# A change to a kernel

A Trainium2 kernel in Tile for eight cores. Each change is traced through the code before it is run; then its result is given, and at the end why.

## The inputs

From the reference program:

~~~python
D_MODEL = 1024
BATCH = 1
SEQ = 1024
DEPTH = 1
MEM_LEN = 256
EPS = 1e-6
SB_HEADS = 16
SB_HEAD_DIM = 64
SB_WIDTH = SB_HEADS * SB_HEAD_DIM
SB_BLOCK = 128
SSD_EXPAND = 2
SSD_INNER = SSD_EXPAND * D_MODEL
SSD_HEAD_DIM = 64
SSD_HEADS = SSD_INNER // SSD_HEAD_DIM
SSD_GROUPS = 4
SSD_HEADS_PER_GROUP = SSD_HEADS // SSD_GROUPS
SSD_STATE = 128
SSD_CONV = 4
SSD_CHUNK = 128
SSD_CONV_DIM = SSD_INNER + 2 * SSD_GROUPS * SSD_STATE
MEM_HEADS = 4
MEM_HEAD_DIM = 256
MEM_WIDTH = MEM_HEADS * MEM_HEAD_DIM
N_BRANCHES = 3
D_FF = 4 * D_MODEL
IN_SIZES = (3 * SB_WIDTH, SSD_INNER, SSD_CONV_DIM, SSD_HEADS, MEM_WIDTH, N_BRANCHES * D_MODEL)
D_IN_PROJ = int(sum(IN_SIZES))
SPLIT_POINTS = tuple(int(v) for v in np.cumsum(IN_SIZES)[:-1])
kernel_name = "hybrid_gated_stickbreak_ssd_memxattn_block"
_drawn_inputs = setup_float32
def setup_float32(seed: int = 0) -> dict:
    key = jax.random.key(0)
    ks = jax.random.split(key, 24)
    nrm = jax.random.normal
    f32 = jnp.float32
    def gain(k, n):
        return 1.0 + 0.05 * nrm(k, (DEPTH, n), f32)
    dt0 = jnp.exp(jax.random.uniform(ks[6], (DEPTH, SSD_HEADS), f32, minval=np.log(1e-3), maxval=np.log(1e-1)))
    dt_bias = dt0 + jnp.log(-jnp.expm1(-dt0))
    return {
        "x": nrm(ks[0], (BATCH, SEQ, D_MODEL), f32),
        "mem": nrm(ks[1], (BATCH, MEM_LEN, D_MODEL), f32),
        "norm_mix_pre": gain(ks[2], D_MODEL),
        "w_in": nrm(ks[3], (DEPTH, D_MODEL, D_IN_PROJ), f32) * D_MODEL ** -0.5,
        "conv_w": nrm(ks[4], (DEPTH, SSD_CONV, SSD_CONV_DIM), f32) * SSD_CONV ** -0.5,
        "conv_b": 0.02 * nrm(ks[5], (DEPTH, SSD_CONV_DIM), f32),
        "dt_bias": dt_bias,
        "a_log": jnp.log(jax.random.uniform(ks[7], (DEPTH, SSD_HEADS), f32, minval=1.0, maxval=16.0)),
        "d_skip": 1.0 + 0.1 * nrm(ks[8], (DEPTH, SSD_HEADS), f32),
        "ssd_norm": gain(ks[9], SSD_INNER),
        "norm_mem": gain(ks[10], D_MODEL),
        "w_mem_kv": nrm(ks[11], (DEPTH, D_MODEL, 2 * MEM_WIDTH), f32) * D_MODEL ** -0.5,
        "w_sb_out": nrm(ks[12], (DEPTH, SB_WIDTH, D_MODEL), f32) * SB_WIDTH ** -0.5,
        "w_ssd_out": nrm(ks[13], (DEPTH, SSD_INNER, D_MODEL), f32) * SSD_INNER ** -0.5,
        "w_mem_out": nrm(ks[14], (DEPTH, MEM_WIDTH, D_MODEL), f32) * MEM_WIDTH ** -0.5,
        "w_o": nrm(ks[15], (DEPTH, D_MODEL, D_MODEL), f32) * D_MODEL ** -0.5,
        "norm_mix_post": gain(ks[16], D_MODEL),
        "norm_mlp_pre": gain(ks[17], D_MODEL),
        "w_up": nrm(ks[18], (DEPTH, D_MODEL, D_FF), f32) * D_MODEL ** -0.5,
        "w_down": nrm(ks[19], (DEPTH, D_FF, D_MODEL), f32) * D_FF ** -0.5,
        "norm_mlp_post": gain(ks[20], D_MODEL),
    }
def setup_float32(seed=0):
    import zlib
    import numpy as np
    out = dict(_drawn_inputs(seed))
    spreads = {}
    factors = {'conv_b': 16.615, 'norm_mem': 8.0, 'd_skip': 7.632, 'ssd_norm': 8.0}
    for name, (base, spread) in spreads.items():
        noise = np.random.default_rng([zlib.crc32(name.encode()), seed]).standard_normal(out[name].shape)
        drawn = base * np.exp(spread * noise) if base else spread * noise
        out[name] = __import__('jax').numpy.asarray(drawn.astype(out[name].dtype))
    for name, factor in factors.items():
        out[name] = (out[name] * factor).astype(out[name].dtype)
    return out
def setup_inputs():
    return {k: jnp.asarray(v).astype(jnp.bfloat16) for k, v in setup_float32(0).items()}
~~~

## The kernel

This version passes the check below. Parts that the changes do not touch are left out, as marked.

~~~python
import contextlib
import concourse.bass as bass
from concourse import mybir
from concourse.replica_groups import get_cc_xor_peer_info
BF = mybir.dt.bfloat16
F32 = mybir.dt.float32
AF = mybir.ActivationFunctionType
OP = mybir.AluOpType
AX = mybir.AxisListType
EPS = 1e-6
ALL = [list(range(8))]
def input_shard_spec():
    return {}
def kernel(tc, ins, outs):
# ... lines 15 to 26 left out
    gid = pid // 2
    par = pid % 2
    V, S, G, T = nc.vector, nc.scalar, nc.gpsimd, nc.tensor
    def mm(o, lhsT, rhs, start, stop):
        return T.matmul(o, lhsT, rhs, start=start, stop=stop, skip_group_check=True)
    with tc.sbuf_pool(name="cst", bufs=1) as cst, tc.sbuf_pool(name="act", bufs=1) as act, tc.sbuf_pool(name="tmp", bufs=2) as tmp, \
# ... lines 33 to 35 left out
        def bank(dt=F32, pool=None):
            if pool is None:
                if mode[0] == 2:
                    mode[1] += 1
                    pool = pzp if mode[1] % 7 % 2 else psp
                else:
                    pool = (psp, pzp)[mode[0]]
            return pool.tile([128, 512] if dt == F32 else [128, 1024], dt, tag="b", name="b" + stg[0])
        mode = [2, 0]
        stg = ["0"]
        s2tag = dict(mem0="A", pr="A", mem1="B", prT="B", qT="C", cbm="C", mgb="C", kT="D", kTb="N", bt="D", mgT="D", h1b="E",
                     ysb="F", u2="F", carry0="G", bcm="E", sbr="G", carry1="H", fo="H", carry2="L", carry3="M", ymT="I", qa="J", qr="K")
        def s2(name, shape=(128, 1024), dt=BF):
            return act.tile(list(shape), dt, name=name, tag=s2tag[name])
        def wslot(cols, name):
            return wbig.tile([128, 8, cols], BF, name=name, tag="w")
        def wload(w, c0, cols, off, src=None):
# ... lines 53 to 68 left out
        wv = wslot(388, "wvdz")
        wload(wv, 0, 128, 2048 + pid * 128)
        wload(wv, 128, 4, 8192 + pid * 4)
        wx = wslot(384, "wx")
        wload(wx, 256, 128, 7168 + gid * 128 + par * 512)
        crow = cst.tile([15, 128], BF, name="crow")
# ... lines 75 to 79 left out
        wq, wk, wmq = wqk[:, :, 0:128], wqk[:, :, 128:256], wqk[:, :, 256:384]
        dtb = cst.tile([128, 4], BF, name="dtb")
        nc.sync.dma_start(out=dtb[:], in_=ins["dt_bias"][0, bass.ds(pid * 4, 4)].partition_broadcast(128))
        alg = cst.tile([128, 4], BF, name="alg")
        nc.sync.dma_start(out=alg[:], in_=ins["a_log"][0, bass.ds(pid * 4, 4)].partition_broadcast(128))
        me = []
# ... lines 86 to 89 left out
        wkk = wslot(256, "wkk")
# ... lines 91 to 100 left out
        nc.sync.dma_start(out=xo[:], in_=x[bass.ds(pid * 128, 128), :])
        gpost = cst.tile([128, 1024], BF, name="gpost")
        gmlp = cst.tile([128, 1024], BF, name="gmlp")
        nc.sync.dma_start(out=gpost[:], in_=ins["norm_mix_post"][0].partition_broadcast(128))
        nc.sync.dma_start(out=gmlp[:], in_=ins["norm_mlp_post"][0].partition_broadcast(128))
        def a2a(dst, src):
            with tc.collective(replica_groups=ALL, shared_outs=[dst], sems=1) as cc:
                cc.remote_dma_broadcast_einops(dst, src, remote_sem=cc.sems[0], rearrange="R p S f -> S p R f")
                cc.wait_inc(cc.sems[0], 16, acquire=[dst])
        chunks = {}
        def big(key, src, shape, tag=None):
            w = act.tile(shape, BF, name="wchunk_" + tag, tag=tag) if tag else wbig.tile(shape, BF, name="wchunk", tag="w")
            nc.sync.dma_start(out=w[:], in_=src)
            chunks[key] = w
        ident = cst.tile([128, 128], BF, name="ident")
        V.memset(ident[:], 1.0)
        tri = cst.tile([128, 128], BF, name="tri")
        V.memset(tri[:], 1.0)
        tril = cst.tile([128, 128], BF, name="tril")
        V.memset(tril[:], 1.0)
        ones = cst.tile([128, 128], BF, name="ones")
        V.memset(ones[:], 1.0)
        umat = cst.tile([128, 128], BF, name="umat")
        V.memset(umat[:], 1.0)
        G.affine_select(out=ident[:], in_=ident[:], compare_op=OP.is_equal, fill=0.0, base=0,
                        pattern=[[-1, 128]], channel_multiplier=1)
        G.affine_select(out=tri[:], in_=tri[:], compare_op=OP.is_ge, fill=0.0, base=0,
                        pattern=[[1, 128]], channel_multiplier=-1)
        G.affine_select(out=tril[:], in_=tril[:], compare_op=OP.is_gt, fill=0.0, base=0,
                        pattern=[[1, 128]], channel_multiplier=-1)
        G.affine_select(out=umat[:], in_=umat[:], compare_op=OP.is_gt, fill=0.0, base=0,
                        pattern=[[-1, 128]], channel_multiplier=1)
        nones = cst.tile([128, 128], BF, name="nones")
        V.memset(nones[:], -1.0)
        ntri = cst.tile([128, 128], BF, name="ntri")
        V.tensor_scalar(ntri[:], tril[:], 1.0, None, op0=OP.subtract)
        nmask = cst.tile([128, 128], BF, name="nmask")
        V.tensor_scalar(nmask[:], tril[:], 1.0, 1e30, op0=OP.subtract, op1=OP.mult)
        nhalf = cst.tile([128, 16], F32, name="nhalf")
        V.memset(nhalf[:], -0.5)
        epsc = cst.tile([128, 1], F32, name="epsc")
        V.memset(epsc[:], EPS)
        prm = cst.tile([128, 64], F32, name="prm")
        pp = bank(BF)
        T.transpose(pp[:, 0:40], prow[:], ident[0:40, 0:40])
        V.tensor_copy(prm[:, 0:40], pp[:, 0:40])
        g_mix, g_mem, g_mlp, g_ssd = prm[:, 0:8], prm[:, 8:16], prm[:, 16:24], prm[:, 24:40]
        exps, silus = [], []
        def switch(name, before):
            pre = S.preload_act_table_set(name)
            for i in before:
                tc.add_manual_dep(pre.ins, i.ins.name, mybir.DependencyInfo(
                    mybir.DependencyClass.NoSync, mybir.DependencyReason.DATA), reason="table set")
            est.enter_context(tc.issue_after(pre.ins))
        switch("natural_log_exp_and_others", [])
        stg[0] = "nrm"
        def rstd_pool(ms, n, nm):
            r = tmp.tile([128, n], F32, name="rs_" + nm, tag="rs_" + nm)
            G.tensor_scalar(r[:], ms, EPS, None, op0=OP.add)
            G.tensor_tensor(r[:], r[:], nhalf[:, 0:n], op=OP.pow)
            return r
        def norm_T(src, dst, gain, i):
            junk = tmp.tile([128, 1024], BF, name="junk", tag="junk", bufs=1)
            ms = tmp.tile([128, 1], F32, name="ms", tag="ms")
            S.activation(junk[:], src[:], AF.Square, scale=1.0 / 32.0, accum_out=ms[:])
            r = rstd_pool(ms[:], 1, "n")
            un = tmp.tile([128, 1024], BF, name="un", tag="un")
            V.tensor_scalar(un[:], src[:], r[:], None, op0=OP.mult)
            p = bank(BF)
            for k in range(8):
                T.transpose(p[:, k * 128:(k + 1) * 128], un[:, k * 128:(k + 1) * 128], ident[:])
            V.tensor_tensor(dst, p[:].rearrange("p (k t) -> p k t", k=8),
                            gain.unsqueeze(2).to_broadcast([128, 8, 128]), op=OP.mult)
        wu = pap.tile([128, 512], F32, name="wu", tag="ya")
        for i in range(90):
            mm(wu[:, 0:128], nones[:], nones[:], True, True)
        uTh = [act.tile([128, 8, 512], BF, name=f"uT{i}", tag=f"uT{i}") for i in range(2)]
        def uTs(k, t0, nt):
            o = t0 % 4 * 128
            return uTh[t0 // 4][:, k, o:o + nt * 128]
        def in_norm(h, pool):
            xs = xh[h]
            ms = tmp.tile([128, 4], F32, name="ms4_", tag="ms4_")
            for t in range(4):
                if t % 2:
                    j_ = tmp.tile([128, 1024], BF, name="jkb", tag="un")
                    V.scalar_tensor_tensor(j_[:], xs[:, t, :], 1.0 / 1024, xs[:, t, :], op0=OP.mult, op1=OP.mult,
                                           accum_out=ms[:, t:t + 1])
                else:
                    j_ = tmp.tile([128, 1024], BF, name="jka", tag="junk", bufs=1)
                    S.activation(j_[:], xs[:, t, :], AF.Square, scale=1.0 / 32.0, accum_out=ms[:, t:t + 1])
            S.activation(ms[:], ms[:], AF.Ln, bias=epsc[:])
            S.activation(ms[:], ms[:], AF.Exp, scale=-0.5)
            for t in range(4):
                V.tensor_scalar(xs[:, t, :], xs[:, t, :], ms[:, t:t + 1], None, op0=OP.mult)
            for k2 in range(4):
                p = bank(BF, pool)
                for t in range(4):
                    for kk in range(2):
                        k = 2 * k2 + kk
                        T.transpose(p[:, kk * 512 + t * 128:kk * 512 + (t + 1) * 128], xs[:, t, k * 128:(k + 1) * 128], ident[:])
                for kk in range(2):
                    k = 2 * k2 + kk
                    if kk:
                        V.tensor_scalar(uTh[h][:, k, :], p[:, kk * 512:kk * 512 + 512], g_mix[:, k:k + 1], None, op0=OP.mult)
                    else:
                        S.activation(uTh[h][:, k, :], p[:, kk * 512:kk * 512 + 512], AF.Copy, scale=g_mix[:, k:k + 1])
        qT = s2("qT")
        kT = [s2("kT"), s2("kTb")]
        vt = act.tile([128, 2, 8, 128], BF, name="vt", tag="vt")
        for i in range(2):
# ... lines 212 to 316 stand in the diff
                cwv = prm[:, 40 + 4 * j + w:41 + 4 * j + w]
                if w == 0:
                    V.tensor_scalar(acc[:], src, cwv, None, op0=OP.mult)
                else:
# ... lines 321 to 400 stand in the diff
                    h = 2 * h2 + hh
# ... lines 402 to 452 stand in the diff
        stg[0] = "conv"
        for h in range(2):
            for j in range(2):
                hs = slice(h * 512, (h + 1) * 512)
                silus.append(S.activation(xc[:, j, hs], xcv[:, j, hs], AF.Silu, bias=prm[:, 52 + j:53 + j]))
        stg[0] = "ssd"
        mode[0] = 1
        cbm = s2("cbm", (128, 8, 128))
        for c2 in range(2):
            p = bank()
            for cc in range(4):
                c = c2 * 4 + cc
                mm(p[:, cc * 128:(cc + 1) * 128], bct[:, 0, c * 128:(c + 1) * 128],
                   bct[:, 1, c * 128:(c + 1) * 128], cc == 0, cc == 3)
            V.tensor_tensor(cbm[:, c2 * 4:c2 * 4 + 4, :], p[:].rearrange("p (a b) -> p a b", a=4),
                            tri[:].unsqueeze(1).to_broadcast([128, 4, 128]), op=OP.mult)
        dcol = cst.tile([128, 2], F32, name="dcol")
        dsv = dsk[:].rearrange("p (t i) -> p t i", t=2)
        V.tensor_copy(dcol[0:64, :], dsv[0:64, :, 0])
        V.tensor_copy(dcol[64:128, :], dsv[64:128, :, 1])
        ddg = cst.tile([128, 2, 128], BF, name="ddg")
        for i in range(2):
            V.tensor_scalar(ddg[:, i, :], ident[:], dcol[:, i:i + 1], None, op0=OP.mult)
        xdt = act.tile([128, 8, 256], BF, name="xdt", tag="xdt")
        xe = act.tile([128, 8, 256], BF, name="xe", tag="xe")
        bt = s2("bt", (128, 8, 128))
        for c2 in range(4):
            p = bank(BF)
            for cc in range(2):
                for j in range(3):
                    c = 2 * c2 + cc
                    T.transpose(p[:, cc * 384 + j * 128: cc * 384 + (j + 1) * 128],
                                (bct[:, 0] if j == 2 else xc[:, j])[:, c * 128:(c + 1) * 128], ident[:])
            for cc in range(2):
                c = 2 * c2 + cc
                V.tensor_tensor(xdt[:, c, :].rearrange("p (h d) -> p h d", h=4),
                                p[:, cc * 384:cc * 384 + 256].rearrange("p (h d) -> p h d", h=4),
                                dt[:, 4 * c:4 * c + 4].unsqueeze(2).to_broadcast([128, 4, 64]), op=OP.mult)
                G.tensor_tensor(xe[:, c, :].rearrange("p (h d) -> p h d", h=4),
                                xdt[:, c, :].rearrange("p (h d) -> p h d", h=4),
                                ex[:, 1, c, :].unsqueeze(2).to_broadcast([128, 4, 64]), op=OP.mult)
            S.activation(bt[:, 2 * c2:2 * c2 + 2, :],
                         p[:, 0:768].rearrange("p (c a) -> p c a", c=2)[:, :, 256:384], AF.Copy)
        hst = act.tile([128, 256], F32, name="hst")
        V.memset(hst[:], 0.0)
        hy = act.tile([128, 2, 8, 256], BF, name="hy", tag="xr")
        hb, yg = hy[:, 0, :, :], hy[:, 1, :, :]
        for c in range(7):
            p = bank()
            mm(p[:, 0:256], bt[:, c, :], xe[:, c, :], True, True)
            V.tensor_tensor(hst[:].rearrange("p (h d) -> p h d", h=4), hst[:].rearrange("p (h d) -> p h d", h=4),
                            ex[:, 2, c, :].unsqueeze(2).to_broadcast([128, 4, 64]), op=OP.mult)
            V.tensor_tensor(hst[:], hst[:], p[:, 0:256], op=OP.add)
            G.tensor_copy(hb[:, c + 1, :], hst[:])
        for c in range(8):
            V.tensor_tensor(dec[:, c, :, :], dec[:, c, :, :], cbm[:, c, :].unsqueeze(1).to_broadcast([128, 4, 128]), op=OP.mult)
            p = bank()
            for i in range(2):
                mm(p[:, i * 128:(i + 1) * 128], xc[:, i, c * 128:(c + 1) * 128], ddg[:, i, :], i == 0, False)
            for h in range(4):
                mm(p[:, h * 64:(h + 1) * 64], dec[:, c, h, :], xdt[:, c, h * 64:(h + 1) * 64], False, False)
            if c > 0:
                mm(p[:, 256:512], bct[:, 1, c * 128:(c + 1) * 128], hb[:, c, :], False, True)
                yt = tmp.tile([128, 256], F32, name="yt", tag="yt")
                V.tensor_tensor(yt[:].rearrange("p (h d) -> p h d", h=4),
                                p[:, 256:512].rearrange("p (h d) -> p h d", h=4),
                                ex[:, 0, c, :].unsqueeze(2).to_broadcast([128, 4, 64]), op=OP.mult)
                V.tensor_tensor(yg[:, c, :], yt[:], p[:, 0:256], op=OP.add)
            else:
                V.tensor_copy(yg[:, c, :], p[:, 0:256])
        stg[0] = "z"
        mode[0] = 0
        zs = act.tile([128, 8, 256], BF, name="zs", tag="zs")
        for t in range(8):
            p = bank()
            for k in range(8):
                mm(p[:, 0:256], uTs(k, t, 1), wv[:, k, 132:388], k == 0, k == 7)
            silus.append(S.activation(zs[:, t, :], p[:, 0:256], AF.Silu))
            G.tensor_tensor(yg[:, t, :], yg[:, t, :], zs[:, t, :], op=OP.mult)
        ssr = act.tile([128, 8, 256], BF, name="ssr")
        a2a(ssr[:], yg)
        stg[0] = "gate"
        ga = act.tile([128, 8, 384], BF, name="ga", tag="ga")
        gr = act.tile([128, 8, 384], BF, name="gr")
        for t in range(8):
            p = bank()
            for k in range(8):
                mm(p[:, 0:384], uTs(k, t, 1), wg[:, k, :], k == 0, k == 7)
            silus.append(S.activation(ga[:, t, :], p[:, 0:384], AF.Tanh, scale=0.5))
            G.tensor_scalar(ga[:, t, :], ga[:, t, :], 0.5, 0.5, op0=OP.mult, op1=OP.add)
        a2a(gr[:], ga[:])
        switch("natural_log_exp_and_others", silus)
        mode[0] = 2
        stg[0] = "outp"
# ... lines 547 to 550 left out
        mgb = s2("mgb", (128, 1024))
        for h in range(2):
            big(("sb", h), w_sb[:, :, h * 512:(h + 1) * 512], [128, 8, 512])
# ... lines 554 to 558 left out
        for bi, key, src in ((0, "sb", sbr), (2, "mo", ymT)):
            for h in range(2):
                hs = slice(h * 512, (h + 1) * 512)
                p = bank()
# ... lines 563 to 570 left out
        stg[0] = "ssdn"
        sst = act.tile([128, 16, 128], BF, name="sst", tag="xdt")
        msg = tmp.tile([128, 4], F32, name="msg")
        junk = tmp.tile([128, 1024], BF, name="junk", tag="junk", bufs=1)
        for g in range(4):
            S.activation(junk[:, 0:512], ssr[:, 2 * g:2 * g + 2, :].rearrange("p a b -> p (a b)"), AF.Square,
                         scale=512.0 ** -0.5, accum_out=msg[:, g:g + 1])
# ... lines 578 to 587 left out
        stg[0] = "outp"
        for h in range(2):
            hs = slice(h * 512, (h + 1) * 512)
# ... lines 591 to 596 left out
        def transp4(src, dst, gain, h):
# ... lines 598 to 600 left out
            pv = p[:, 0:512].rearrange("p (a b) -> p a b", a=4)
# ... lines 602 to 611 left out
        stg[0] = "wo"
# ... lines 613 to 625 left out
        for h in range(2):
            hs = slice(h * 512, (h + 1) * 512)
# ... lines 628 to 634 left out
        u2 = s2("u2", (128, 8, 128))
        for h in range(2):
            hs = slice(h * 512, (h + 1) * 512)
            V.scalar_tensor_tensor(h1b[:, hs], mg2[:, hs], rm[:], xo[:, hs], op0=OP.mult, op1=OP.add)
            transp4(h1b, u2, g_mlp, h)
        for h in range(2):
            hs = slice(h * 512, (h + 1) * 512)
            G.tensor_scalar(h1[:, hs], mg2[:, hs], rm[:], None, op0=OP.mult)
            G.tensor_tensor(h1[:, hs], h1[:, hs], xo[:, hs], op=OP.add)
        stg[0] = "ffn"
# ... lines 645 to 676 left out
        for h in range(2):
            hs = slice(h * 512, (h + 1) * 512)
# ... lines 679 to 686 left out
        for h in range(2):
            hs = slice(h * 512, (h + 1) * 512)
            V.scalar_tensor_tensor(fo[:, h, :], fg[:, hs], rf[:], h1[:, hs], op0=OP.mult, op1=OP.add)
        with tc.collective(replica_groups=ALL, shared_outs=[t[:] for t in foa], sems=2) as cc:
            for arm in tc.SwitchCoreId([mybir.EngineType.Pool]):
                r = arm.logical % 8
                if r:
                    to = get_cc_xor_peer_info(arm.logical, r, node_id_4=arm.node_id_4)
                    for h in range(2):
                        cc.remote_dma(foa[h][:, r, :], fo[:, h, :], remote_sem=cc.sems[h], pid=to.peer_pid,
                                      routing_id=to.peer_routing_id, dma_engine_mask=to.peer_dma_mask)
                else:
                    cc.wait_entry_barrier(synchronizes=[t[:] for t in foa])
# ... lines 700 to 702 left out
                    for h in range(2):
                        cc.wait_inc(cc.sems[h], n, acquire=[foa[h][:]])
        ov = out[0].rearrange("(r p) c -> p r c", p=128)
        with tc.If(pid == 0):
            for h in range(2):
                hs = slice(h * 512, (h + 1) * 512)
                nc.sync.dma_start(out=ov[:, 0, hs], in_=fo[:, h, :])
            for h in range(2):
                hs = slice(h * 512, (h + 1) * 512)
                for a, b in ((1, 4), (4, 8)):
                    nc.sync.dma_start(out=ov[:, a:b, hs], in_=foa[h][:, a:b, :])
~~~

## The check

Each version is built for the chip and then run in the instruction-level simulator with its race detector on. The run must end, and the outputs must be finite and agree with the reference within bounds. A version can fail by a data race, a semaphore race, a deadlock, NaN or inf, wrong values, a read of memory that it has not written, or a refusal by the build. The simulator fills memory that was never written with NaN and refuses most reads of bytes that still belong to an earlier tile. Tile gives a tile its slot at its first write; tiles of one tag take their slots in the order in which the code first writes them, while other ready work may be reordered; a deadlock over slots is found when the kernel is built.

## Change 1, to the kernel above

~~~diff
--- before.py
+++ after.py
@@ -212,105 +212,68 @@
             G.memset(kT[i][64 - 64 * i:128 - 64 * i, :], 0.0)
             G.memset(vt[:, i, :, 64 - 64 * i:128 - 64 * i], 0.0)
         dtr = act.tile([128, 8, 4], F32, name="dtr")
-        def proj_qkv(h):
-            stg[0] = "qk"
-            for w in (wk, wq):
-                p = bank()
+        def proj_qk(h, w):
+            p = bank()
+            for k in range(8):
+                mm(p[:], w[:, k, :], uTs(k, h * 4, 4), k == 0, k == 7)
+            hs = slice(h * 512, (h + 1) * 512)
+            def evac():
+                if w is wk:
+                    V.tensor_copy(kT[0][0:64, hs], p[0:64, :])
+                    S.activation(kT[1][64:128, hs], p[64:128, :], AF.Copy)
+                else:
+                    V.tensor_scalar(qT[:, hs], p[:], 0.125, None, op0=OP.mult)
+            return evac
+        def proj_v(t0):
+            p = bank()
+            for i in range(2):
                 for k in range(8):
-                    mm(p[:], w[:, k, :], uTs(k, h * 4, 4), k == 0, k == 7)
-                hs = slice(h * 512, (h + 1) * 512)
-                with tc.high_priority():
-                    if w is wk:
-                        V.tensor_copy(kT[0][0:64, hs], p[0:64, :])
-                        S.activation(kT[1][64:128, hs], p[64:128, :], AF.Copy)
-                    else:
-                        V.tensor_scalar(qT[:, hs], p[:], 0.125, None, op0=OP.mult)
-            stg[0] = "vdt"
-            for t in range(4 * h + 3, 4 * h - 1, -1):
-                p = bank()
-                for k in range(8):
-                    mm(p[:, 0:132], uTs(k, t, 1), wv[:, k, 0:132], k == 0, k == 7)
-                with tc.high_priority():
-                    V.tensor_copy(vt[:, 0, t, 0:64], p[:, 0:64])
-                    S.activation(vt[:, 1, t, 64:128], p[:, 64:128], AF.Copy)
-                with tc.high_priority():
-                    V.tensor_tensor(dtr[:, t, :], p[:, 128:132], dtb[:], op=OP.add)
+                    mm(p[:, i * 132:i * 132 + 132], uTs(k, t0 + i, 1), wv[:, k, 0:132], i == 0 and k == 0, k == 7)
+            pv = p[:, 0:264].rearrange("p (t c) -> p t c", t=2)
+            def evac():
+                V.tensor_copy(vt[:, 0, t0:t0 + 2, 0:64], pv[:, :, 0:64])
+                S.activation(vt[:, 1, t0:t0 + 2, 64:128], pv[:, :, 64:128], AF.Copy)
+                V.tensor_tensor(dtr[:, t0:t0 + 2, :], pv[:, :, 128:132], dtb[:].unsqueeze(1).to_broadcast([128, 2, 4]), op=OP.add)
+            return evac
         mode[0] = 0
+        stg[0] = "nrm"
         in_norm(1, pzp)
-        proj_qkv(1)
+        stg[0] = "qk"
+        proj_qk(1, wk)()
+        proj_qk(1, wq)()
         stg[0] = "nrm"
         in_norm(0, psp)
-        proj_qkv(0)
-        stg[0] = "sb"
+        stg[0] = "vdt"
+        proj_v(6)()
+        proj_v(4)()
         ysb = s2("ysb", (128, 8, 128))
         carry = [s2(f"carry{i}") for i in range(4)]
         for c in carry:
             G.memset(c[:], 0.0)
-        yacc = [pap.tile([128, 512], F32, name=f"yacc{0}", tag="ya")]
-        for ch in (1, 0):
-            ya = yacc[0] if ch == 1 else pap.tile([128, 512], F32, name="yacc1", tag="ya")
-            first = [True, True]
-            for kb in range(4 * ch + 3, -1, -1):
-                q0 = max(kb * 128, ch * 512)
-                n = (ch + 1) * 512 - q0
-                o = q0 - ch * 512
-                diag = kb >= 4 * ch
-                for i in range(2):
-                    z = pzp.tile([128, 512], F32, tag="b", name="zb")
-                    mm(z[:, 0:n], kT[i][:, kb * 128:(kb + 1) * 128], qT[:, q0:q0 + n], True, not diag)
-                    if diag:
-                        mm(z[:, 0:128], ident[:], nmask[:], False, True)
-                    e = tmp.tile([128, 512], BF, name="e", tag="e", bufs=4)
-                    S.activation(e[:, 0:n], z[:, 0:n], AF.Exp)
-                    V.tensor_scalar(e[:, 0:n], e[:, 0:n], 2.0 ** 50, None, op0=OP.min)
-                    ll = e
-                    S.activation(ll[:, 0:n], e[:, 0:n], AF.Ln, bias=1.0)
-                    V.tensor_tensor(ll[:, 0:n], z[:, 0:n], ll[:, 0:n], op=OP.max)
-                    last = kb == 4 * ch + 3
-                    nc_ = n - 128 if diag else n
-                    mm(z[:, 0:n], ntri[:], ll[:, 0:n], False, nc_ == 0)
-                    c, cn = carry[i + 2 * (kb % 2)], carry[i + 2 * ((kb + 1) % 2)]
-                    if nc_ > 0:
-                        mm(z[:, n - nc_:n], nones[:], c[:, q0 + n - nc_:q0 + n], False, True)
-                    if kb > 0:
-                        V.tensor_tensor(cn[:, q0:q0 + n], c[:, q0:q0 + n], ll[:, 0:n], op=OP.add)
-                    wt = tmp.tile([128, 512], BF, name="wt", tag="wt", bufs=4)
-                    exps.append(S.activation(wt[:, 0:n], z[:, 0:n], AF.Exp))
-                    mm(ya[:, o:512], vt[:, i, kb, :], wt[:, 0:n], first[0], kb == 0 and i == 1)
-                    first[0] = False
-            V.tensor_copy(ysb[:, 4 * ch:4 * ch + 4, :], ya[:].rearrange("p (c t) -> p c t", c=4))
-        stg[0] = "ssdt"
         dt = act.tile([128, 32], F32, name="dt")
         da = act.tile([128, 32], BF, name="da")
-        dtf = dtr[:].rearrange("p c h -> p (c h)")
         de = tmp.tile([128, 32], F32, name="de")
-        with tc.high_priority():
-            S.activation(de[:], dtf, AF.Exp)
-            V.tensor_scalar(de[:], de[:], 2.0 ** 50, None, op0=OP.min)
-            S.activation(dt[:], de[:], AF.Ln, bias=1.0)
-            V.tensor_tensor(dt[:], dt[:], dtf, op=OP.max)
-            na = cst.tile([128, 4], F32, name="na")
-            S.activation(na[:], alg[:], AF.Exp)
-            V.tensor_scalar(na[:], na[:], -1.0, None, op0=OP.mult)
-            V.tensor_tensor(da[:].rearrange("p (c h) -> p c h", c=8), dt[:].rearrange("p (c h) -> p c h", c=8),
-                            na[:].unsqueeze(1).to_broadcast([128, 8, 4]), op=OP.mult)
-        p = bank()
-        mm(p[:, 0:32], tri[:], da[:], True, False)
-        mm(p[:, 32:64], umat[:], da[:], False, False)
-        mm(p[:, 64:96], ones[:], da[:], False, True)
+        na = cst.tile([128, 4], F32, name="na")
         ex = act.tile([128, 3, 8, 4], F32, name="ex")
-        with tc.high_priority():
-            S.activation(ex[:].rearrange("p a c h -> p (a c h)"), p[:, 0:96], AF.Exp)
-        stg[0] = "bc"
-        pp = bank(BF)
-        T.transpose(pp[:, 0:15], crow[:], ident[0:15, 0:15])
-        with tc.high_priority():
-            V.tensor_copy(prm[:, 40:55], pp[:, 0:15])
-            nbb = cst.tile([128, 1], F32, name="nbb")
-            V.tensor_scalar(nbb[:], prm[:, 54:55], -1.0, None, op0=OP.mult)
+        dec = act.tile([128, 8, 4, 128], BF, name="dec", tag="dec")
         xr = act.tile([128, 3, 1027], BF, name="xr", tag="xr")
         V.memset(xr[:, :, 0:3], 0.0)
-        def conv(dst, h, j):
+        nbb = cst.tile([128, 1], F32, name="nbb")
+        bcm = s2("bcm")
+        bcg = [wbig.tile([128, 8, 512], BF, name=f"bcg{h}", tag="w") for h in range(2)]
+        bct = act.tile([128, 2, 1024], BF, name="bct")
+        mT = act.tile([128, 8, 256], BF, name="mT", tag="mT")
+        kvm = act.tile([128, 512], BF, name="kvm")
+        kva = act.tile([128, 8, 512], BF, name="kva", tag="xc")
+        qa = s2("qa", (128, 8, 128))
+        qr = s2("qr", (128, 8, 128))
+        xcv = act.tile([128, 2, 1024], BF, name="xcv", tag="zs")
+        pr = s2("pr", (128, 4, 256))
+        prT = s2("prT", (128, 8, 128))
+        ymT = s2("ymT", (128, 8, 128))
+        nmx = tmp.tile([128, 4], F32, name="nmx")
+        sm = tmp.tile([128, 4], F32, name="sm")
+        def conv4(h, j, dst):
             acc = tmp.tile([128, 512], F32, name="acc", tag="tt")
             for w in range(4):
                 src = xr[:, j, w + h * 512:w + h * 512 + 512]
@@ -321,80 +284,133 @@
                     V.scalar_tensor_tensor(dst if w == 3 and dst is not None else acc[:], src, cwv, acc[:],
                                            op0=OP.mult, op1=OP.add)
             return acc
-        bcm = s2("bcm")
-        bcg = [wbig.tile([128, 8, 512], BF, name=f"bcg{h}", tag="w") for h in range(2)]
-        for h in range(2):
+        def xproj(h, j, c0):
+            stg[0] = "xbc"
             p = bank()
             for k in range(8):
-                mm(p[:], wx[:, k, 256:384], uTs(k, h * 4, 4), k == 0, k == 7)
-            with tc.high_priority():
-                V.tensor_copy(xr[:, 2, 3 + h * 512:3 + (h + 1) * 512], p[:])
-        for h in range(2):
-            with tc.high_priority():
-                acc = conv(None, h, 2)
+                mm(p[:], wx[:, k, c0:c0 + 128], uTs(k, h * 4, 4), k == 0, k == 7)
+            return lambda: V.tensor_copy(xr[:, j, 3 + h * 512:3 + (h + 1) * 512], p[:])
+        def seg(c):
+            stg[0] = "ssdt"
+            dtri = tmp.tile([128, 4, 128], BF, name="dtri", tag="dtri")
+            G.tensor_tensor(dtri[:], tri[:].unsqueeze(1).to_broadcast([128, 4, 128]),
+                            da[:, 4 * c:4 * c + 4].unsqueeze(2).to_broadcast([128, 4, 128]), op=OP.mult)
+            p = bank()
+            mm(p[:], umat[:], dtri[:].rearrange("p a b -> p (a b)"), True, True)
+            return lambda: exps.append(S.activation(dec[:, c, :, :].rearrange("p a b -> p (a b)"), p[:], AF.Exp))
+        def mainq():
+            stg[0] = "qk"
+            yield 2.1, proj_qk(0, wk)
+            yield 1.1, proj_v(2)
+            yield 1.1, proj_v(0)
+            yield 2.1, xproj(0, 2, 256)
+            yield 2.1, xproj(1, 2, 256)
+            stg[0] = "qk"
+            yield 2.1, proj_qk(0, wq)
+            stg[0] = "memq"
+            for h in (0, 1):
+                p = bank()
+                for k in range(8):
+                    mm(p[:], wmq[:, k, :], uTs(k, h * 4, 4), k == 0, k == 7)
+                def ev(h=h, p=p):
+                    V.tensor_scalar(qa[:, h * 4:h * 4 + 4, :], p[:].rearrange("p (a b) -> p a b", a=4), 1.0 / 16, None, op0=OP.mult)
+                    if h:
+                        a2a(qr[:], qa[:])
+                yield 2.1, ev
+            for u in range(4):
+                h, j = u // 2, u % 2
+                yield 2.1, xproj(h, j, j * 128)
+                yield .26, seg(2 * u)
+                yield .26, seg(2 * u + 1)
+        def sideq():
+            nop = lambda: None
+            stg[0] = "bc"
+            pp = bank(BF)
+            T.transpose(pp[:, 0:15], crow[:], ident[0:15, 0:15])
+            def ev():
+                V.tensor_copy(prm[:, 40:55], pp[:, 0:15])
+                V.tensor_scalar(nbb[:], prm[:, 54:55], -1.0, None, op0=OP.mult)
+                S.activation(na[:], alg[:], AF.Exp)
+                V.tensor_scalar(na[:], na[:], -1.0, None, op0=OP.mult)
+            yield 0, ev
+            for t in range(2):
+                junk = tmp.tile([128, 1024], BF, name="junk", tag="junk", bufs=1)
+                ms = tmp.tile([128, 1], F32, name="ms", tag="ms")
+                S.activation(junk[:], me[t][:], AF.Square, scale=1.0 / 32.0, accum_out=ms[:])
+                r = rstd_pool(ms[:], 1, "n")
+                yield 0, nop
+                un = tmp.tile([128, 1024], BF, name="un", tag="un")
+                V.tensor_scalar(un[:], me[t][:], r[:], None, op0=OP.mult)
+                yield 0, nop
+                stg[0] = "kv"
+                p = bank(BF)
+                for k in range(8):
+                    T.transpose(p[:, k * 128:(k + 1) * 128], un[:, k * 128:(k + 1) * 128], ident[:])
+                def ev(p=p, t=t):
+                    V.tensor_tensor(mT[:, :, t * 128:(t + 1) * 128], p[:].rearrange("p (k t) -> p k t", k=8),
+                                    g_mem.unsqueeze(2).to_broadcast([128, 8, 128]), op=OP.mult)
+                yield .55, ev
+            yield 0, nop
+            stg[0] = "kv"
+            p = bank()
+            for k in range(8):
+                mm(p[:, 0:256], wkk[:, k, 0:128], mT[:, k, :], k == 0, False)
+            for t in range(2):
+                for k in range(8):
+                    mm(p[:, 256 + t * 128:384 + t * 128], mT[:, k, t * 128:(t + 1) * 128], wkk[:, k, 128:256], False, k == 7)
+            def ev2():
+                V.tensor_copy(kvm[:], p[:])
+                with tc.collective(replica_groups=ALL, shared_outs=[kva[:]], sems=1) as cc:
+                    cc.remote_dma_broadcast_einops(kva[:], kvm[:], remote_sem=cc.sems[0], repeat="R p f -> S p R f")
+                    cc.wait_inc(cc.sems[0], 16, acquire=[kva[:]])
+            yield 2.2, ev2
+            yield "dt"
+            dtf = dtr[:].rearrange("p c h -> p (c h)")
+            S.activation(de[:], dtf, AF.Exp)
+            yield 0, nop
+            V.tensor_scalar(de[:], de[:], 2.0 ** 50, None, op0=OP.min)
+            yield 0, nop
+            S.activation(dt[:], de[:], AF.Ln, bias=1.0)
+            yield 0, nop
+            V.tensor_tensor(dt[:], dt[:], dtf, op=OP.max)
+            V.tensor_tensor(da[:].rearrange("p (c h) -> p c h", c=8), dt[:].rearrange("p (c h) -> p c h", c=8),
+                            na[:].unsqueeze(1).to_broadcast([128, 8, 4]), op=OP.mult)
+            yield 0, nop
+            stg[0] = "ssdt"
+            p = bank()
+            mm(p[:, 0:32], tri[:], da[:], True, False)
+            mm(p[:, 32:64], umat[:], da[:], False, False)
+            mm(p[:, 64:96], ones[:], da[:], False, True)
+            yield .1, lambda: S.activation(ex[:].rearrange("p a c h -> p (a c h)"), p[:, 0:96], AF.Exp)
+            yield "bc"
+            for h in range(2):
+                acc = conv4(h, 2, None)
+                yield 0, nop
                 sg = tmp.tile([128, 512], F32, name="sg", tag="tt")
                 S.activation(sg[:], acc[:], AF.Exp, bias=nbb[:], scale=-1.0)
+                yield 0, nop
                 V.tensor_scalar(sg[:], sg[:], 2.0 ** 50, None, op0=OP.min)
+                yield 0, nop
                 S.activation(sg[:], sg[:], AF.Ln, bias=1.0)
                 exps.append(S.activation(sg[:], sg[:], AF.Exp, scale=-1.0))
+                yield 0, nop
                 V.scalar_tensor_tensor(bcm[:, h * 512:(h + 1) * 512], acc[:], prm[:, 54:55], sg[:], op0=OP.add, op1=OP.mult)
-        stg[0] = "kv"
-        mT = act.tile([128, 8, 256], BF, name="mT", tag="mT")
-        for t in range(2):
-            with tc.high_priority():
-                norm_T(me[t], mT[:, :, t * 128:(t + 1) * 128], g_mem, t)
-        kvm = act.tile([128, 512], BF, name="kvm")
-        p = bank()
-        for k in range(8):
-            mm(p[:, 0:256], wkk[:, k, 0:128], mT[:, k, :], k == 0, False)
-        for t in range(2):
-            for k in range(8):
-                mm(p[:, 256 + t * 128:384 + t * 128], mT[:, k, t * 128:(t + 1) * 128], wkk[:, k, 128:256], False,
-                   k == 7)
-        with tc.high_priority():
-            V.tensor_copy(kvm[:], p[:])
-        kva = act.tile([128, 8, 512], BF, name="kva", tag="xc")
-        with tc.collective(replica_groups=ALL, shared_outs=[kva[:]], sems=1) as cc:
-            inc = cc.remote_dma_broadcast_einops(kva[:], kvm[:], remote_sem=cc.sems[0], repeat="R p f -> S p R f")
-            cc.wait_inc(cc.sems[0], 16, acquire=[kva[:]])
-        stg[0] = "memq"
-        qa = s2("qa", (128, 8, 128))
-        for h in (0, 1):
-            p = bank()
-            for k in range(8):
-                mm(p[:], wmq[:, k, :], uTs(k, h * 4, 4), k == 0, k == 7)
-            with tc.high_priority():
-                V.tensor_scalar(qa[:, h * 4:h * 4 + 4, :], p[:].rearrange("p (a b) -> p a b", a=4), 1.0 / 16, None,
-                                op0=OP.mult)
-        qr = s2("qr", (128, 8, 128))
-        a2a(qr[:], qa[:])
-        bct = act.tile([128, 2, 1024], BF, name="bct")
-        with tc.collective(replica_groups=ALL, shared_outs=[t[:] for t in bcg], sems=2) as cc:
+                yield 0, nop
+            yield "qm"
+            with tc.collective(replica_groups=ALL, shared_outs=[t[:] for t in bcg], sems=2) as cc:
+                for h in range(2):
+                    cc.remote_dma_broadcast_einops(bcg[h][:], bcm[:, h * 512:(h + 1) * 512], remote_sem=cc.sems[h],
+                                                   repeat="R p f -> S p R f")
+                for h in range(2):
+                    cc.wait_inc(cc.sems[h], 16, acquire=[bcg[h][:]])
             for h in range(2):
-                cc.remote_dma_broadcast_einops(bcg[h][:], bcm[:, h * 512:(h + 1) * 512], remote_sem=cc.sems[h],
-                                               repeat="R p f -> S p R f")
-            for h in range(2):
-                cc.wait_inc(cc.sems[h], 16, acquire=[bcg[h][:]])
-        for h in range(2):
-            nc.sync.dma_start(out=bct[:, :, h * 512:(h + 1) * 512], in_=bcg[h][:, bass.ds(gid * 2, 2), :])
-        stg[0] = "xbc"
-        xc = act.tile([128, 2, 1024], BF, name="xc", tag="xc")
-        dec = act.tile([128, 8, 4, 128], BF, name="dec", tag="dec")
-        def seg(c):
-            dtri = tmp.tile([128, 4, 128], BF, name="dtri", tag="dtri")
-            with tc.high_priority():
-                G.tensor_tensor(dtri[:], tri[:].unsqueeze(1).to_broadcast([128, 4, 128]),
-                                da[:, 4 * c:4 * c + 4].unsqueeze(2).to_broadcast([128, 4, 128]), op=OP.mult)
-            p = bank()
-            mm(p[:], umat[:], dtri[:].rearrange("p a b -> p (a b)"), True, True)
-            with tc.high_priority():
-                exps.append(S.activation(dec[:, c, :, :].rearrange("p a b -> p (a b)"), p[:], AF.Exp))
-        yms = [None]
-        def mem_attn():
+                nc.sync.dma_start(out=bct[:, :, h * 512:(h + 1) * 512], in_=bcg[h][:, bass.ds(gid * 2, 2), :])
+            yield "u0"
+            conv4(0, 0, xcv[:, 0, 0:512])
+            yield "u1"
+            conv4(0, 1, xcv[:, 1, 0:512])
+            yield "u2"
             stg[0] = "memattn"
-            pr = s2("pr", (128, 4, 256))
-            nmx = tmp.tile([128, 4], F32, name="nmx")
-            sm = tmp.tile([128, 4], F32, name="sm")
             for h2 in range(2):
                 p = bank()
                 for hh in range(2):
@@ -402,51 +418,152 @@
                     for j in range(2):
                         mm(p[:, hh * 256:(hh + 1) * 256], qr[:, 2 * h + j, :], kva[:, 2 * h + j, 0:256],
                            hh == 0 and j == 0, j == 1)
-                V.tensor_reduce(nmx[:, 2 * h2:2 * h2 + 2], p[:].rearrange("p (a b) -> p a b", a=2), axis=AX.X, op=OP.max)
-                V.tensor_scalar(nmx[:, 2 * h2:2 * h2 + 2], nmx[:, 2 * h2:2 * h2 + 2], -1.0, None, op0=OP.mult)
-                for hh in range(2):
-                    h = 2 * h2 + hh
-                    exps.append(S.activation(pr[:, h, :], p[:, hh * 256:(hh + 1) * 256], AF.Exp, bias=nmx[:, h:h + 1],
-                                             accum_out=sm[:, h:h + 1]))
+                def ev(p=p, h2=h2):
+                    V.tensor_reduce(nmx[:, 2 * h2:2 * h2 + 2], p[:].rearrange("p (a b) -> p a b", a=2), axis=AX.X, op=OP.max)
+                    V.tensor_scalar(nmx[:, 2 * h2:2 * h2 + 2], nmx[:, 2 * h2:2 * h2 + 2], -1.0, None, op0=OP.mult)
+                    for hh in range(2):
+                        h = 2 * h2 + hh
+                        exps.append(S.activation(pr[:, h, :], p[:, hh * 256:(hh + 1) * 256], AF.Exp, bias=nmx[:, h:h + 1],
+                                                 accum_out=sm[:, h:h + 1]))
+                yield .55, ev
+            yield 0, nop
             V.reciprocal(sm[:], sm[:])
             V.tensor_tensor(pr[:], pr[:], sm[:].unsqueeze(2).to_broadcast([128, 4, 256]), op=OP.mult)
-            yield
+            yield 0, nop
             stg[0] = "memattn"
-            prT = s2("prT", (128, 8, 128))
             p = bank(BF)
             for h in range(4):
                 for j in range(2):
                     T.transpose(p[:, (2 * h + j) * 128:(2 * h + j + 1) * 128], pr[:, h, j * 128:(j + 1) * 128], ident[:])
-            V.tensor_copy(prT[:].rearrange("p a b -> p (a b)"), p[:])
-            yield
+            yield .55, lambda p=p: V.tensor_copy(prT[:].rearrange("p a b -> p (a b)"), p[:])
+            yield 0, nop
             stg[0] = "memattn"
-            ymT = yms[0] = s2("ymT", (128, 8, 128))
             for h2 in range(2):
                 p = bank()
                 for q in range(4):
-                    s = h2 * 4 + q
-                    h = s // 2
+                    s_ = h2 * 4 + q
+                    h = s_ // 2
                     for j in range(2):
-                        mm(p[:, q * 128:(q + 1) * 128], kva[:, s, 256 + j * 128:384 + j * 128], prT[:, 2 * h + j, :],
+                        mm(p[:, q * 128:(q + 1) * 128], kva[:, s_, 256 + j * 128:384 + j * 128], prT[:, 2 * h + j, :],
                            q == 0 and j == 0, j == 1)
-                V.tensor_copy(ymT[:, h2 * 4:h2 * 4 + 4, :], p[:].rearrange("p (a b) -> p a b", a=4))
-            yield
-        xcv = act.tile([128, 2, 1024], BF, name="xcv", tag="zs")
-        ma = mem_attn()
-        for u in range(4):
-            h, j = u // 2, u % 2
-            if u:
-                next(ma)
-            stg[0] = "xbc"
-            p = bank()
-            for k in range(8):
-                mm(p[:], wx[:, k, j * 128:(j + 1) * 128], uTs(k, h * 4, 4), k == 0, k == 7)
-            with tc.high_priority():
-                V.tensor_copy(xr[:, j, 3 + h * 512:3 + (h + 1) * 512], p[:])
-            conv(xcv[:, j, h * 512:(h + 1) * 512], h, j)
-            seg(2 * u)
-            seg(2 * u + 1)
-        ymT = yms[0]
+                yield .55, lambda p=p, h2=h2: V.tensor_copy(ymT[:, h2 * 4:h2 * 4 + 4, :], p[:].rearrange("p (a b) -> p a b", a=4))
+            conv4(1, 0, xcv[:, 0, 512:1024])
+            yield "u3"
+            conv4(1, 1, xcv[:, 1, 512:1024])
+        units = []
+        for ch in (1, 0):
+            for kb in range(4 * ch + 3, -1, -1):
+                for i in range(2):
+                    q0 = max(kb * 128, ch * 512)
+                    units.append(dict(ch=ch, kb=kb, i=i, q0=q0, n=(ch + 1) * 512 - q0, o=q0 - ch * 512, diag=kb >= 4 * ch))
+        yac = {}
+        NU = len(units)
+        wsum = sum(0.4 + u["n"] / 512 for u in units)
+        def s_z(u):
+            z = u["z"] = pzp.tile([128, 512], F32, tag="b", name="zb")
+            n, kb = u["n"], u["kb"]
+            mm(z[:, 0:n], kT[u["i"]][:, kb * 128:(kb + 1) * 128], qT[:, u["q0"]:u["q0"] + n], True, not u["diag"])
+            if u["diag"]:
+                mm(z[:, 0:128], ident[:], nmask[:], False, True)
+        def s_exp1(u):
+            n = u["n"]
+            u["e"] = tmp.tile([128, 512], BF, name="e", tag="e", bufs=4)
+            S.activation(u["e"][:, 0:n], u["z"][:, 0:n], AF.Exp)
+            V.tensor_scalar(u["e"][:, 0:n], u["e"][:, 0:n], 2.0 ** 50, None, op0=OP.min)
+        def s_ln(u):
+            n, e = u["n"], u["e"]
+            S.activation(e[:, 0:n], e[:, 0:n], AF.Ln, bias=1.0)
+        def s_max(u):
+            n, e, q0 = u["n"], u["e"], u["q0"]
+            V.tensor_tensor(e[:, 0:n], u["z"][:, 0:n], e[:, 0:n], op=OP.max)
+            if u["kb"] > 0:
+                c, cn = carry[u["i"] + 2 * (u["kb"] % 2)], carry[u["i"] + 2 * ((u["kb"] + 1) % 2)]
+                V.tensor_tensor(cn[:, q0:q0 + n], c[:, q0:q0 + n], e[:, 0:n], op=OP.add)
+        def s_tri(u):
+            n, q0 = u["n"], u["q0"]
+            m = n - 128 if u["diag"] else n
+            mm(u["z"][:, 0:n], ntri[:], u["e"][:, 0:n], False, m == 0)
+            if m > 0:
+                c = carry[u["i"] + 2 * (u["kb"] % 2)]
+                mm(u["z"][:, n - m:n], nones[:], c[:, q0 + n - m:q0 + n], False, True)
+        def s_exp2(u):
+            n = u["n"]
+            u["w"] = tmp.tile([128, 512], BF, name="wt", tag="wt", bufs=4)
+            exps.append(S.activation(u["w"][:, 0:n], u["z"][:, 0:n], AF.Exp))
+        def s_av(u):
+            ch, kb, i = u["ch"], u["kb"], u["i"]
+            new = ch not in yac
+            if new:
+                yac[ch] = pap.tile([128, 512], F32, name="yacc", tag="ya")
+            ya = yac[ch]
+            mm(ya[:, u["o"]:512], vt[:, i, kb, :], u["w"][:, 0:u["n"]], new, kb == 0 and i == 1)
+            if kb == 0 and i == 1:
+                late.append(lambda: V.tensor_copy(ysb[:, 4 * ch:4 * ch + 4, :], ya[:].rearrange("p (c t) -> p c t", c=4)))
+        late = []
+        mq, sq = mainq(), sideq()
+        done = {"main": 0.0, "n": 0, "blk": None, "mend": False, "send": False}
+        gate_at = {"dt": 3, "bc": 6, "qm": 9, "u0": 11, "u1": 14, "u2": 15, "u3": 20}
+        def run_side():
+            if done["send"]:
+                return
+            if done["blk"] is not None:
+                if done["n"] < gate_at[done["blk"]]:
+                    return
+                done["blk"] = None
+            try:
+                r = next(sq)
+            except StopIteration:
+                done["send"] = True
+                return
+            if isinstance(r, str):
+                done["blk"] = r
+                run_side()
+            else:
+                done["main"] += r[0]
+                late.append(r[1])
+        def fill(target):
+            todo = late[:]
+            late.clear()
+            for f in todo:
+                f()
+            if todo:
+                done["n"] = done["m"]
+            run_side()
+            run_side()
+            while done["main"] < target and not done["mend"]:
+                try:
+                    r = next(mq)
+                except StopIteration:
+                    done["mend"] = True
+                    break
+                done["main"] += r[0]
+                done["m"] = done.get("m", 0) + 1
+                late.append(r[1])
+        done["m"] = 0
+        stg[0] = "sb"
+        EN = mybir.EngineType
+        with tc.manual_schedule(engines={EN.PE, EN.Activation, EN.DVE}):
+            acc_w = 0.0
+            for t in range(NU + 3):
+                if t >= 2 and t - 2 < NU:
+                    s_tri(units[t - 2])
+                if t < NU:
+                    s_z(units[t])
+                if t >= 3:
+                    s_av(units[t - 3])
+                if t >= 1 and t - 1 < NU:
+                    s_ln(units[t - 1])
+                    s_max(units[t - 1])
+                if t >= 2 and t - 2 < NU:
+                    s_exp2(units[t - 2])
+                if t < NU:
+                    s_exp1(units[t])
+                    acc_w += 0.4 + units[t]["n"] / 512
+                fill(32.0 * acc_w / wsum)
+            while not (done["mend"] and done["send"]) or late:
+                fill(1e9)
+        xc = act.tile([128, 2, 1024], BF, name="xc", tag="xc")
+        stg[0] = "sb"
         sbr = s2("sbr", (128, 8, 128))
         a2a(sbr[:], ysb[:])
         switch("silu_and_others", exps)
~~~

### Trace

1. The diff, hunk by hunk.
 - Projections: `proj_qkv` becomes `proj_qk` (one `psp` bank, [128,512]) and `proj_v` (two token blocks per bank, columns 0:132 and 132:264). Evacuations become closures. They touch `kT`, `qT`, `vt`, `dtr`.
 - Stick-breaking: the loop becomes staged functions over 24 units, with `z` on `pzp` tag "b", `e` and `wt` with `bufs=4`, `carry`, and `ya` on `pap`.
 - Tiles `dt`, `da`, `ex`, `dec`, `xr`, `bcm`, `bcg`, `bct`, `mT`, `kva`, `qa`, `qr`, `xcv`, `pr`, `prT`, `ymT` are declared earlier, with the same tags.
 - dt, B/C, memory and x work moves into generators `mainq` and `sideq`, driven by `fill` through `late` and `gate_at`. PE, Activation and DVE run under `manual_schedule`. Three collectives (`kva`, `qr`, `bcg`) move inside it.
 - `xc` is declared after the block.

2. `proj_v` start flags: `i == 0 and k == 0`. For i=0 the start clears the bank's bits over all 2 KiB. Columns 132:264 then meet clear bits at i=1, k=0, overwrite, and accumulate for k=1..7. The Trainium skill's PSUM page gives that overwrite rule. The view [128,2,132] splits into 64, 64 and 4 columns, matching `vt[:, 0, t0:t0+2, 0:64]`, its partner, and `dtr[:, t0:t0+2, :]`. VectorE and ScalarE may both read PSUM.

3. Does projected data arrive before the units use it? Before the block the code has `proj_qk(1, wk)()`, `proj_qk(1, wq)()`, `proj_v(6)()`, `proj_v(4)()`: K, Q and V for blocks 4 to 7. The rest depends on `fill`, so the targets are needed. The weights sum to 27.6, so each weight counts 1.159. Targets by t: 0.75, 1.51, 2.55, 3.59, 4.93, 6.26, 7.88, 9.51, 11.13, 12.75, 14.38, 16.0, 17.6, 19.2, 20.9, 22.5, 23.2, 24.0, 25.0, 26.1, 27.4, 28.7, 30.4, 32.

4. Run of `fill` (m = main items issued):
 - t0: `pp` bank, norm, `proj_qk(0, wk)`; main 2.1, m=1.
 - t1: transpose bank, 2.65. t3: second transpose bank plus `proj_v(2)`, 4.3, m=2. t4: kv bank, 6.5, then gate "dt" holds.
 - t6: `proj_v(0)` and `xproj(0, 2)`, m=4. t7 and t8: dt chain; `xproj(1, 2)`, m=5.
 - t9: cumsum bank and `proj_qk(0, wq)`, m=6. t10: B/C conv, memq. t12: memq, m=8. t13: xproj, m=9.
 - t14: seg, seg, xproj: three banks, m=12. t15: "qm" and "u0" pass. t16: two segs, m=14. t17: "u1" passes; xproj, m=15.
 - t18: two memattn banks. t20: transpose bank and a seg. t21: two side banks and a seg: three banks. t22: last xproj, m=18. t23: two segs, m=20. t24: n=20 opens "u3"; the side ends.
 K block 3 is used by unit 8 at t=8 and evacuated at t1. V blocks 2 and 3 are used at t=11 and evacuated at t4. V blocks 0 and 1 are used at t=15 and evacuated at t7. Q columns 0:512 are used at t=16 and evacuated at t10. Every producer comes first.

5. Gates against their readers. "dt" 3: `dtr` blocks 0 to 3 are items 2 and 3. "bc" 6: `xr[:, 2]` is items 4 and 5. "qm" 9: both `wmq` reads are items 7 and 8. "u0" 11 needs item 9, "u1" 14 needs item 12, "u2" 15 covers conv4(1,0), whose fill is item 15, and "u3" 20 needs item 18. `done["n"] = done["m"]` is set only after the pending closures are traced, so n counts evacuated items. `seg(0)` at t14 reads `da` from t8.

6. Can PE stop on a `psp` slot whose release is traced later? This is the dangerous shape: in one `fill`, banks are filled and their evacuations come only in the next, behind `s_exp1` of the next unit on DVE, which needs a later PE matmul. With more banks per fill than slots, this would be a cycle. The maximum from step 4 is three. The pool sizes are left out, so this holds if `psp` has at least three slots. The final `fill(1e9)` could dump many banks, but main is exhausted at t23, where only two remain. No cycle is found.

7. `pzp`: with three slots, `s_z(t)` needs the slot of unit t-3, whose last reader `s_exp2` ran at iteration t-1. Three slots suffice. `e` lives from t to t+2, and `wt` from its exp2 to the next iteration's `s_av`; four slots cover both. `ya`: unit 15's `s_av` at t=18 appends the copy, the `fill` of t=18 traces it, and the second `ya` is written at t=19. One bank is enough.

8. Carry hazard: the add now precedes the triangular matmul. `s_tri(t-2)` reads `carry[i + 2*(kb%2)]`, overwritten by unit t's `s_max` at iteration t+1. The previous write was unit t-4's, at t-3. For kb=7, 6, 5 the fresh columns 768:896 and 640:768 are still memset zeros. Semantics match the old loop, and `z` is read by `s_max` before `s_tri` accumulates.

9. Late-bound closures: `ev2` and the `ex` lambda use generator variable `p`. Both run at the head of the next `fill`. Between, at most one further `run_side` happens, reaching the dt exp or a gate or conv4, none of which reassigns `p`. Loop closures in memattn bind `p=p`. `evac` captures its call's locals, and `w is wk` compares the same object.

10. Side data split by yields: after the second `mT` evacuation closure comes `yield 0, nop`, so kv matmuls are traced at t4, after t3's closure ran. After the two exp closures of memattn at t18 come t19's leading evacuations, then the reciprocal. `prT` likewise: transposed at t20, copied at t21 before the products. Each read follows its write in program order.

11. Tags: `pr` and `prT` reuse the `mem` tiles, last read at t2. `bcg` takes "w" slots when written at t15, after `wkk` (t4) and the q/k/mem weights (t12) are finished; `wx` is still needed but was also live in the old order. `kva` and `xc` share a tag, `xc` first written after memattn. `xr`'s memset precedes `hy`. Space does not grow.

12. Table sets: Exp, Ln, Square and Copy stay under the first `switch`. The silu load waits for `exps`; Activation is in written order in the block, whose last ACT work is the last unit's `s_exp2`, which is in `exps`. Collectives sit on all cores in identical order.

13. Forecast: no fault follows from the printed lines. The riskiest access is the bank fill inside `fill` under fixed engine order; three banks at most per fill, each evacuated at the head of the next, closes it. The hidden pool sizes and `manual_schedule` itself leave some doubt, chiefly of a deadlock.

Verdict before the run: it passes the check (chance of passing: 83 in 100).

### Result

The version passed the check.

## Why change 1 passed

A near version read memory that it had not written, or went out of bounds:

~~~text
concourse.bass_interp.WorkerFailure: Worker process crashed during simulation: 1 (exit code 1), 2 (exit code 1), 3 (exit code 1), 4 (exit code 1), 5 (exit code 1), 6 (exit code 1), 7 (exit code 1), 8 (exit code 1)
Worker 1 raised RuntimeError: Attempt to read data for sbuf tensor dtr_301 (id: 40) accessed memory that's partially uninitialized
(The other workers' errors are in this exception's `raised`, and on stderr.)
~~~

From that version to this one:

~~~diff
--- before.py
+++ after.py
@@ -365,4 +365,5 @@
                     cc.wait_inc(cc.sems[0], 16, acquire=[kva[:]])
             yield 2.2, ev2
+            yield "dt"
             dtf = dtr[:].rearrange("p c h -> p (c h)")
             S.activation(de[:], dtf, AF.Exp)
@@ -502,5 +503,5 @@
         mq, sq = mainq(), sideq()
         done = {"main": 0.0, "n": 0, "blk": None, "mend": False, "send": False}
-        gate_at = {"bc": 6, "qm": 9, "u0": 11, "u1": 14, "u2": 15, "u3": 20}
+        gate_at = {"dt": 3, "bc": 6, "qm": 9, "u0": 11, "u1": 14, "u2": 15, "u3": 20}
         def run_side():
             if done["send"]:
~~~

The easiest break is `S.activation(de[:], dtf, AF.Exp)`, which reads all 32 columns of `dtr`. Only `proj_v(6)()` and `proj_v(4)()` run before the manual block, so token blocks 0 to 3 depend on main items 2 and 3, spread over iterations by `fill`.

Recounted, the item `yield 2.2, ev2` is traced at t=4, where `done["n"]` is 2. `proj_v(2)` has been evacuated at the head of that fill; `proj_v(0)` is not issued until t=6 and is evacuated at t=7.

`yield "dt"` with `"dt": 3` holds the chain until `done["n"]` reaches 3. That happens at t=7, where n=4, after the closure that writes blocks 0 and 1.

Without those two lines the second `run_side()` at t=4 goes straight on to the Exp, with 8 of 32 columns unwritten. That fits the message: `dtr_301` is "partially uninitialized". The message does not name the reader. The only other printed read of `dtr`, the `OP.max` into `dt`, needs the Ln of this Exp's result, so the Exp reads first; both stand in the chain that the gate holds.

The deciding rule is that Tile draws dependencies from the accesses traced so far, so a read is ordered only behind writes already traced. That `manual_schedule` keeps the engines in written order is read from its name and use; the fault does not need it. In the earlier kernel `proj_qkv(0)` stood wholly before the chain.

On a chip. No chip run of this version is shown, and a pass in the simulator leaves that open.

The trace in hindsight. The forecast was right. Step 5 decided it: `"dt" 3: dtr blocks 0 to 3 are items 2 and 3`, with n counting evacuated items. The trace did not say how early an ungated chain would run.

The recount agrees on the weight sum 27.6, all targets (the 28.7 at t=21 is 28.75, cut short), the item numbers, the gates and the three-bank maximum. One list is incomplete: step 8's "For kb=7, 6, 5 the fresh columns 768:896 and 640:768" gives kb=7 no range; its fresh columns are 896:1024, also zeros, as are 512:640 for kb=4, which it leaves out. Step 9's "reaching the dt exp or a gate or conv4" is too wide: in this version the `run_side` after `ev2` (t=4) stops at "dt" and the one after the `ex` lambda (t=9) at "bc", so only a gate is reached; its conclusion about `p` holds.

Step 6 rested on left-out pool sizes, step 11 on the unprinted number of "w" slots. The pass settles, for the check, its open doubt about a deadlock under `manual_schedule`.

To carry over. When straight-line code becomes generators interleaved by a budget, count for each gated reader how many producer items are evacuated, not merely issued, at the iteration where the read is traced, covering every slice it reads.
